# A change to a kernel

A Trainium2 kernel in raw Bass. Each change is traced through the code before it is run; then its result is given, and at the end why.

## The inputs

From the reference program:

~~~python
D_MODEL = 2048
BATCH = 1
SEQ = 256
DEPTH = 1
DEC_BATCH = 8
DEC_SEQ = 1
PAST_LEN = 2048
PAGE_SIZE = 128
EPS = 1e-6
MIX_WIDTH = D_MODEL
GLA_WIDTH = MIX_WIDTH // 2
GDN_WIDTH = MIX_WIDTH - GLA_WIDTH
GLA_HEADS = 4
GLA_DV = GLA_WIDTH // GLA_HEADS
GLA_DK = GLA_DV // 2
GLA_KW = GLA_HEADS * GLA_DK
GLA_GATE_RANK = 16
GLA_GATE_TEMP = 16.0
GDN_HEADS = 8
GDN_DV = GDN_WIDTH // GDN_HEADS
GDN_DK = GDN_DV
GDN_KW = GDN_HEADS * GDN_DK
GDN_VW = GDN_HEADS * GDN_DV
GDN_CONV_DIM = 2 * GDN_KW + GDN_VW
CONV_W = 4
CHUNK = 64
N_MEM = 256
XA_HEADS = 4
XA_HD = D_MODEL // XA_HEADS
D_FF = ((8 * D_MODEL + 767) // 768) * 256
IN_SIZES = (GLA_KW, GLA_KW, GLA_WIDTH, GLA_WIDTH, GLA_GATE_RANK, GDN_CONV_DIM, GDN_VW, GDN_HEADS, GDN_HEADS)
IN_COLS = sum(IN_SIZES)
kernel_name = "hybrid_gla_gdn_memory_decoder"
~~~

The reference program's inputs, by name, type and shape:

~~~text
x_prompt: float32 [1, 256, 2048]
x_sample: float32 [8, 1, 2048]
mem_prompt: float32 [1, 256, 2048]
cache_mem_k: float32 [1, 8, 256, 4, 512]
cache_mem_v: float32 [1, 8, 256, 4, 512]
state_gla: float32 [1, 8, 4, 128, 256]
state_gdn: float32 [1, 8, 8, 128, 128]
state_conv: float32 [1, 8, 3, 3072]
g_mix: float32 [1, 2048]
w_in: float32 [1, 2048, 7200]
gla_w_gate2: float32 [1, 16, 512]
gla_b_gate: float32 [1, 512]
gla_g_out: float32 [1, 256]
gdn_conv_w: float32 [1, 4, 3072]
gdn_a_log: float32 [1, 8]
gdn_dt_bias: float32 [1, 8]
gdn_g_out: float32 [1, 128]
w_out: float32 [1, 2048, 2048]
g_xattn: float32 [1, 2048]
g_mem: float32 [1, 2048]
xa_w_q: float32 [1, 2048, 2048]
xa_w_k: float32 [1, 2048, 2048]
xa_w_v: float32 [1, 2048, 2048]
xa_w_o: float32 [1, 2048, 2048]
g_ffn: float32 [1, 2048]
ffn_w_gate: float32 [1, 2048, 5632]
ffn_w_up: float32 [1, 2048, 5632]
ffn_w_down: float32 [1, 5632, 2048]
g_final: float32 [2048]
~~~

## The kernel

This version passes the check below. Parts that the changes do not touch are left out, as marked.

~~~python
from contextlib import ExitStack
import concourse.bass as bass
from concourse import mybir
F32 = mybir.dt.float32
R32 = mybir.dt.float32r
U32 = mybir.dt.uint32
ACT = mybir.ActivationFunctionType
ALU = mybir.AluOpType
AX_X = mybir.AxisListType.X
ds = bass.ds
P = 128
D = 2048
KT = D // P
T = 256
NB = 8
TT = T + NB
NC = T // P
EPS = 1e-6
GH, GDK, GDV = 4, 128, 256
HB = 8
RANK = 16
CT = 3 * HB
# ... lines 23 to 40 left out
class Phase:
    def __init__(self, name, slots, k, s0, u0, t0):
        self.name, self.slots, self.k, self.s0, self.u0, self.t0 = name, slots, k, s0, u0, t0
        self.down = k == DK_
        self.loops = slots // 2
# ... lines 46 to 48 left out
def plan():
    runs = [("strip", 1, KT), ("gdn", 12, KT), ("gla", 8, KT), ("r", 4, KT), ("z", 4, KT), ("w_out", 8, KT), ("x_q", 8, KT),
# ... lines 51 to 54 left out
    for name, slots, k in runs:
        out[name] = Phase(name, slots, k, s, u, t)
        s += slots
        u += 1 if name == "strip" else 2 * slots
        t += 1 if name == "strip" else slots if k == DK_ else 2 * slots
    return out
def build(nc, a, o):
    PH = plan()
    LAST = PH["dn1"]
    with ExitStack() as ctx:
# ... lines 65 to 69 left out
        def place(name, shape, dt, at=None):
            n = 4
            for d in shape[1:]:
                n *= d
            if at is None:
                at = Here.at
                Here.at += (n + 31) // 32 * 32
            return nc.alloc_sbuf_tensor_at(name, shape, dt, offset=at)
        cols = place("cols", [P, 87], F32)
        convw = place("convw", [P, CW * CT], F32)
        ident = place("ident", [P, P], F32)
        ones = place("ones", [P, P], F32)
        tri = place("tri", [P, P], F32)
        levels = place("levels", [P, LEVELS, P], F32)
        consts = place("consts", [P, 2], F32)
# ... lines 85 to 87 left out
        sq = place("sq", [P, 2, TT], F32)
# ... lines 89 to 96 left out
        act_hi = place("act_hi", [P, KT, TT], R32)
        act_lo = place("act_lo", [P, KT, TT], R32)
        M0 = Here.at
        cv = place("cv", [P, CT, TT], F32)
        gla = place("gla", [P, 32, TT], F32)
        S0 = Here.at
        strip = place("strip", [P, TT], F32)
        tail = place("tail", [P, 11, CT], F32)
        pre = place("pre", [P, 2, CW - 1 + TT], F32)
        G0 = Here.at
        cst = place("cst", [P, CT, 3 * NB], F32)
        cacc = place("cacc", [P, 2, TT], F32)
        B0 = Here.at
# ... lines 110 to 112 left out
        cwrows = place("cwrows", [CW * CT, P], F32, C0 + 512)
        crows = place("crows", [3 * NB, CT * P], F32, C0 + 1024)
        UNIT = 16 * P * 4
        gE = [place(f"gE{b}", [P, GH, T], F32, C0 + 4096 * b) for b in range(2)]
        gst = place("gst", [P, NB, GH, GDV], F32, C0 + UNIT)
        A1 = C0 + UNIT + 32768
        gq = [place(f"gq{b}", [P, GH, T], F32, A1 + 8192 * b) for b in range(2)]
        gk = [place(f"gk{b}", [P, GH, T], F32, A1 + 8192 * b + 4096) for b in range(2)]
        gb = place("gb", [P, GH, T], F32, A1 + 16384)
        gsc = place("gsc", [P, GH * NC, P], F32, A1 + 20480)
        gkd = place("gkd", [P, GH, T], F32, A1)
        gkdt = place("gkdt", [P, GH * NC, P], F32, A1 + 4096)
        gqd = place("gqd", [P, GH, P], F32, A1 + 8192)
        gs1 = place("gs1", [P, GH, GDV], F32, B0 + 8192)
        gsf = place("gsf", [P, GH, GDV], F32, B0 + 12288)
        gz = place("gz", [P, GH, TT], F32, B0)
        gaz = place("gaz", [P, GH, TT], F32, B0 + 4224)
        w2 = place("w2", [RANK, GH * GDK], F32, B0 + 8448)
        tails = place("tails", [4 * CT, 3, P], F32, B0 + 10496)
        gvt = place("gvt", [P, NC, GH * GDV], F32, B0)
        gvrow = place("gvrow", [NB, GH * GDV], F32, A1 + 12288)
        ges = place("ges", [P, GH, NB], F32, G0)
        gqe = place("gqe", [P, GH, NB], F32, G0 + 128)
        gkq = place("gkq", [P, GH, NB], F32, G0 + 256)
        gks = place("gks", [P, GH, NB], F32, G0 + 384)
        gel = place("gel", [P, GH, 1], F32, G0 + 512)
        got = place("got", [P, 8, NB], F32, G0 + 544)
        U = place("U", [P, 16, P], F32, C0)
        Tm = place("Tm", [P, 16, P], F32, C0 + UNIT)
        Y = place("Y", [P, 16, P], F32, C0 + 2 * UNIT)
        Bt = place("Bt", [P, 16, P], F32, C0 + 3 * UNIT)
        Lt = place("Lt", [P, 16, P], F32, C0 + 4 * UNIT)
# ... lines 145 to 151 stand in the diff
        nw = place("nw", [P, HB, P], F32, B0 + 8192)
        bs1 = place("bs1", [P, HB, P], F32, B0 + 12288)
        uu = place("uu", [P, 16, P], F32, S0)
        bsf = place("bsf", [P, HB, P], F32, B0)
        urow = place("urow", [HB * NB, P], F32, B0 + 4096)
        sbc = place("sbc", [P, 2, NB * HB], F32, B0 + 4608)
        sdiag = place("sdiag", [NB, 2, NB, HB], F32, C0 + 8 * UNIT)
        skq = place("skq", [P, NB, HB], F32, C0 + 8 * UNIT + 512)
        su = place("su", [P, NB, HB], F32, B0 + 5888)
        so = place("so", [P, NB, HB], F32, B0 + 6144)
        skq2 = place("skq2", [P, NB, HB], F32, B0 + 6400)
        nsq = gla[:, 8:16, :]
# ... lines 164 to 180 left out
        sc_s = sq[:, 0, 0:2 * NB * XH].rearrange("p (m n) -> p m n", m=2)
        pT_s = sq[:, 0, 2 * NB * XH:4 * NB * XH].rearrange("p (m n) -> p m n", m=2)
        sc_b = sq[:, 0, 4 * NB * XH:4 * NB * XH + 2 * XH].rearrange("p (m h) -> p m h", m=2)
        p_s = sq[0:NB * XH, 1, 0:NM]
        window = sq[:, 0, 5 * NB * XH:7 * NB * XH - 1]
# ... lines 186 to 195 left out
        ps = ctx.enter_context(nc.psum_tensor("ps", [P, 8, 512], F32))
# ... lines 197 to 229 left out
        gla_done = sem("gla_done")
# ... lines 231 to 245 left out
        conv_done = sem("conv_done")
# ... lines 247 to 302 left out
        def products(pe, ph, i, u, hi, lo, k0=0):
            b, n = (ph.u0 + u) % 2, ph.u0 + 4 * i + u
            t = ph.t0 + ph.per * i + (u % 2 if ph.down else u)
            first = not ph.down or u < 2
            last = not ph.down or u >= 2
            if first:
                pe.wait_ge(acc_free, t + (3 if ph.narrow else 1))
            pe.wait_ge(lo_split, n + 1 + LO_CREDIT)
            kk = k0 + (DK_ * (u // 2) if ph.down else 0)
            for k in range(ph.k):
                for m, (w, v) in enumerate(((w_lo, hi), (w_hi, lo), (w_hi, hi))):
                    mm = pe.matmul(ps[:, acc(ph, u), 0:ph.cols], w[b][:, k, :], v[:, kk + k, 0:ph.cols],
                                   start=first and k == 0 and m == 0,
                                   stop=last and k == ph.k - 1 and m == 2)
            mm.then_inc(units_done, 1)
        def acc(ph, u):
            return (ph.t0 + (u % 2 if ph.down else u)) % 4
        def phase_pe(pe, ph, hi, lo):
            with pe.Fori(0, ph.loops) as i:
                for u in range(4):
                    products(pe, ph, i, u, hi, lo)
# ... lines 324 to 335 left out
        N = {}
# ... lines 337 to 346 left out
        def W(eng, name, n):
            eng.wait_ge(N[name], n)
# ... lines 349 to 352 left out
        def dve_take(dve):
            R = rstd[:, :]
            def residual(ph, i, u, base, gain):
                n = i * 2 + (u - 2) if ph.down else i * 4 + u
                tile_wait(dve, ph, i, u)
                dve.tensor_tensor(x[:, ds(n, 1), :], x[:, ds(n, 1), :], out_of(ph, u), ALU.add).then_inc(x_ready, 1)
                dve.wait_ge(x_ready, n + base + KT + 1)
                if gain is not None:
                    g = cols[:, ds(n + gain, 1)]
                    dve.tensor_scalar(act_hi[:, ds(n, 1), :], x[:, ds(n, 1), :], g, None, ALU.mult).then_inc(x_split, 1)
                    dve.wait_ge(x_split, n + base + 1)
                    dve.scalar_tensor_tensor(out=act_lo[:, ds(n, 1), :], in0=x[:, ds(n, 1), :], scalar=g,
                                             in1=act_hi[:, ds(n, 1), :], op0=ALU.mult, op1=ALU.subtract)\
                       .then_inc(acc_free, 1)
            def scaled(dst, r):
                def f(ph, i, u):
                    tile_wait(dve, ph, i, u)
                    dve.tensor_tensor(dst[:, ds(i * 4 + u, 1), 0:ph.cols], out_of(ph, u), r, ALU.mult)\
                       .then_inc(acc_free, 1)
                return f
            def gdn(ph, i, u):
# ... lines 374 to 376 left out
                dve.wait_ge(conv_done, i * 4 + u + 1)
                dve.tensor_tensor(pre[:, b, 3:3 + TT], out_of(ph, u), R, ALU.mult).then_inc(acc_free, 1)
                dve.wait_ge(acc_free, ph.t0 + n + 1 + ACC_CREDIT)
                for j in range(CW):
                    w = convw[:, ds(n + j * CT, 1)]
                    for dst, src in ((cacc[:, b, 0:T], pre[:, b, j:j + T]),
                                     (cacc[:, b, T:TT], cst[:, ds(n, 1), j * NB:(j + 1) * NB] if j < CW - 1
# ... lines 384 to 391 left out
            def gate_up(half):
                def f(ph, i, u):
# ... lines 394 to 405 left out
                    dve.tensor_copy(ff_hi[:, ds(n, 1), :], f_s[:, b, :]).then_inc(gate_in, 1)
                    dve.wait_ge(gate_in, 2 * c + 2)
                    dve.tensor_tensor(ff_lo[:, ds(n, 1), :], f_s[:, b, :], ff_hi[:, ds(n, 1), :], ALU.subtract)\
                       .then_inc(ff_split, 1)
                return f
            def down(last):
                def f(ph, i, u):
# ... lines 413 to 416 left out
                    ins = dve.tensor_tensor(x[:, ds(n, 1), :], x[:, ds(n, 1), :], out_of(ph, u), ALU.add)
# ... lines 418 to 421 left out
        G2 = [a["gla_w_gate2"][0], a["gla_b_gate"][0]]
# ... lines 423 to 427 left out
        def heads_of(bank):
            return ps[:, bank, :].rearrange("p (u t) -> p u t", u=4)
# ... lines 430 to 435 left out
        def _(sp):
# ... lines 437 to 440 left out
                sp.dma_start(grows[r0:r0 + n, :], src.rearrange("(r p) -> r p", p=P)).then_inc(rows_landed, 16)
            sp.dma_start(cwrows[:, :], a["gdn_conv_w"][0].rearrange("j (t p) -> (j t) p", p=P)).then_inc(rows_landed, 16)
            sp.dma_start(crows[:, :], a["state_conv"][0].rearrange("b j c -> (b j) c")).then_inc(crows_landed, 16)
            sp.dma_start(xrows[:, :, :], a["x_prompt"][0].rearrange("(c p) d -> p c d", p=P)).then_inc(xrows_landed, 16)
            sp.dma_start(xsrow[:, :], a["x_sample"].rearrange("b s d -> (b s) d")).then_inc(xrows_landed, 16)
            load(sp, PH["strip"], 0, 0)
            sp.dma_start(w2[:, :], G2[0]).then_inc(scalars_landed, 16)
            sp.dma_start(dtb[:, :], a["gdn_dt_bias"][0].partition_broadcast(P)).then_inc(scalars_landed, 16)
            sp.dma_start(alog[:, :], a["gdn_a_log"][0].partition_broadcast(P)).then_inc(scalars_landed, 16)
            sp.dma_start(o["conv_s"][0][:, 0:CW - 2, :], a["state_conv"][0][:, 1:CW - 1, :]).then_inc(outs, 16)
            def stream(name):
                ph = PH[name]
                with sp.Fori(0, ph.loops) as i:
                    for j in range(2):
                        load(sp, ph, i, j)
            stream("gdn")
            stream("gla")
            stream("r")
            stream("z")
            for j in range(2):
                load(sp, PH["w_out"], 0, j)
            sp.wait_ge(units_done, PH["w_out"].u0 + UNIT_CREDIT)
            sp.dma_start(gst[:, :, :, :], a["state_gla"][0].rearrange("b h k v -> k b h v")).then_inc(N["sstate_landed"], 16)
            W(sp, "tails_copied", 3)
            sp.dma_start(o["conv_p"][0, 0].rearrange("j (t p) -> (j t) p", p=P), tails[0:3 * CT, 0, :]).then_inc(tails_out, 16)
            for b in range(NB):
                sp.dma_start(o["conv_s"][0][b, CW - 2].rearrange("(t p) -> t p", p=P),
                             tails[(b % 4) * CT:(b % 4 + 1) * CT, 1 + b // 4, :]).then_inc(tails_out, 16)
# ... lines 469 to 483 left out
            def rest(name, first):
                ph = PH[name]
                if first:
                    with sp.Fori(1, ph.loops) as i:
# ... lines 488 to 496 left out
            def key_cache(b, h):
                sp.dma_start(kc[h][:, :, :], a["cache_mem_k"][0][ds(b, 1), :, h, :].rearrange("o (m p) d -> p (o m) d", p=P))\
                  .then_inc(kc_landed[h], 16)
            def store_rows(dst, c0, n):
                return sp.dma_start(o[dst][0, 0].rearrange("(c p) h d -> p c (h d)", p=P)[:, :, ds(c0, n)],
                                    vm[:, :, ds(c0, n)])
            for name, b0 in (("mem_k", 0), ("mem_v", NB // 2)):
# ... lines 504 to 517 left out
                with sp.Fori(1, ph.loops) as i:
# ... lines 519 to 551 left out
        def _(pool):
# ... lines 553 to 571 left out
            def squares(k, waits, src, width):
# ... lines 573 to 578 left out
                with pool.Fori(0, KT // 2) as i:
                    for b in range(2):
                        n = i * 2 + b
                        waits(n)
                        pool.tensor_tensor(sq[:, b, 0:width], src[:, ds(n, 1), 0:width], src[:, ds(n, 1), 0:width],
                                           ALU.mult).then_inc(sq_ready, 1)
                        pool.wait_ge(sq_ready, n + base + 1)
                        pool.tensor_tensor(ssq[:, 0:width], ssq[:, 0:width], sq[:, b, 0:width], ALU.add)\
# ... lines 587 to 623 left out
            with pool.Fori(0, KT // 2) as i:
                for b in range(2):
                    n = i * 2 + b
                    W(pool, "m_turned", n + 1)
                    pool.tensor_copy(mt[b], mrows[:, :, ds(i * 2 * P + b * P, P)]).then_inc(mt_ready, 1)
                    pool.wait_ge(m_squared, n + 1 + 2)
                    pool.wait_ge(ssq_ready, n + 2 * KT)
                    pool.tensor_tensor(ssq[:, 0:NM], ssq[:, 0:NM], sq[:, b, 0:NM], ALU.add).then_inc(ssq_ready, 1)
            with pool.Fori(0, KT // 2) as i:
                for b in range(2):
                    pool.wait_ge(acc_free, i * 2 + (PH["mem_k"].t0 + b + 1 + ACC_CREDIT))
                    pool.tensor_copy(kT[:, ds(i * 2 + b, 1), :], vt[b]).then_inc(k_kept, 1)
# ... lines 636 to 640 left out
        def _(pe):
            def turn(dst, src):
                return pe.transpose(dst, src, ident[0:src.shape[0], 0:src.shape[0]])
            def sum_squares(k, width):
                pe.wait_ge(ssq_ready, KT * k)
                pe.matmul(ps[:, 7, 0:width], ones[:, :], ssq[:, 0:width], start=True, stop=True).then_inc(sum_ready, 1)
# ... lines 647 to 649 left out
            turn(ps[:, 4, P:P + CW * CT], cwrows[:, :])
            pe.wait_ge(crows_landed, 16)
            for t in range(CT):
# ... lines 653 to 660 left out
                    turn(ps[:, W4 + k % 4, c * P:(c + 1) * P], xrows[:, c, k * P:(k + 1) * P])
                turn(ps[:, W4 + k % 4, T:TT], xsrow[:, k * P:(k + 1) * P]).then_inc(x_turned, 1)
            pe.wait_ge(x_taken, KT)
# ... lines 664 to 670 stand in the diff
            for c in range(NC):
                turn(ps[:, 0, c * P:(c + 1) * P], strip[:, c * P:(c + 1) * P])
            turn(ps[0:NB, 0, 2 * P:3 * P], strip[:, T:TT])
            pe.wait_ge(conv_done, CT + 2)
            for g, (j0, nj) in enumerate(((0, 3), (3, 4), (7, 4))):
                mm = turn(ps[0:nj * CT, 1, g * P:(g + 1) * P], tail[:, j0:j0 + nj, :].rearrange("p j t -> p (j t)"))
            mm.then_inc(N["turned"], 1)
            pe.wait_ge(scalars_landed, 16 * 3)
            for h in range(GH):
                mm = pe.matmul(ps[:, 4 + h, 0:TT], w2[:, h * P:(h + 1) * P], strip[0:RANK, :], start=True, stop=True)
            mm.then_inc(N["gla_pre"], 1)
            W(pe, "gdn_g", 1)
            for c in range(NC):
                pe.matmul(ps[:, 2, c * HB:(c + 1) * HB], tri[:, :], sm(G_)[:, :, c], start=True, stop=True)
                mm = pe.matmul(ps[:, 2, (2 + c) * HB:(3 + c) * HB], ones[:, :], sm(G_)[:, :, c], start=True, stop=True)
# ... lines 686 to 688 left out
            for n in range(NC * 8):
                c, t = n // 8, n % 8
                mm = turn(unit_ps(4, n), gla[:, 8 + t, c * P:(c + 1) * P])
            mm.then_inc(N["gla_turned"], 1)
            for l in range(LEVELS):
                qs, ks = (gla[:, 0:GH, :], gla[:, GH:2 * GH, :]) if l == 0 else (gq[l % 2], gk[l % 2])
# ... lines 695 to 707 left out
            for t in range(8):
                mm = turn(ps[0:NB, 2 + t // 4, (t % 4) * P:(t % 4 + 1) * P], gla[:, 8 + t, T:TT])
            mm.then_inc(N["gla_turned"], 1)
            W(pe, "gla_tok", 8)
            for h in range(GH):
                pe.matmul(ps[:, h // 2, (h % 2) * GDV:(h % 2 + 1) * GDV], gkdt[:, 2 * h, :],
                          gvt[:, 0, h * GDV:(h + 1) * GDV], start=True, stop=True)
# ... lines 715 to 723 left out
            for h in range(GH):
                mm = pe.matmul(ps[:, h // 2, (h % 2) * GDV:(h % 2 + 1) * GDV], gkdt[:, 2 * h + 1, :],
                               gvt[:, 1, h * GDV:(h + 1) * GDV], start=True, stop=True)
# ... lines 727 to 730 left out
            pe.matmul(ps[:, 4, 0:GH * NB], ones[:, :], gkq[:, :, :].rearrange("p h b -> p (h b)"), start=True, stop=True)
            for b in range(NB):
# ... lines 733 to 739 left out
                bank = (0, 2, 6)[b % 3]
                for m in range(2):
                    mm = pe.matmul(ps[:, bank + m, :], ident[0:NB, b:b + 1].broadcast_to([NB, P]),
# ... lines 743 to 776 stand in the diff
                    tok = slice(c * P, (c + 1) * P)
                    at_n = slice(n * P, (n + 1) * P)
                    pe.matmul(ps[:, b0, at_n], sm(G_)[:, h, c:c + 1].broadcast_to([P, P]), tri[:, :], start=True, stop=True)
                    pe.matmul(ps[:, b0 + 1, at_n], sm(BETA)[:, h, c:c + 1].broadcast_to([P, P]), ident[:, :],
                              start=True, stop=True)
                    pe.matmul(ps[:, b0 + 2, at_n], cv[:, 8 + h, tok], cv[:, 8 + h, tok], start=True, stop=True)
                    mm = pe.matmul(ps[:, b0 + 3, at_n], cv[:, 8 + h, tok], cv[:, h, tok], start=True, stop=True)
# ... lines 784 to 827 left out
            for m in range(2):
                pe.matmul(ps[:, 2, m * 64:(m + 1) * 64], ones[0:NB, :],
                          sdiag[:, m, :, :].rearrange("p b h -> p (b h)"), start=True, stop=True)
            pe.matmul(ps[:, 2, 2 * 64:3 * 64], ones[:, :], skq[:, :, :].rearrange("p b h -> p (b h)"), start=True, stop=True)
            def on_state(b):
                for h in range(HB):
                    n = b * HB + h
                    mm = pe.matmul(ps[:, 3, 2 * n:2 * n + 2], bst[:, b, h, :], cv[:, h:h + 9:8, T + b],
# ... lines 836 to 848 left out
            for g in range(2):
                W(pe, "gdn_e3", g + 1)
                for n in range(4):
                    h = 4 * g + n
                    pe.matmul(unit_ps(4 + g, n), bs1[:, h, :], cv[:, h, P:T], start=True, stop=False)
# ... lines 854 to 866 left out
            for g in range(16):
# ... lines 868 to 874 left out
                if g == 3:
                    W(pe, "norm_sq", 2)
                    for t in range(HB):
                        if t >= 4:
                            W(pe, "norm_rb", GH + 1 + t - 3)
                        pe.matmul(ps[:, (0, 1, 2, 7)[t % 4], 0:TT], ones[:, :], nsq[:, t, :], start=True, stop=True)\
                          .then_inc(N["norm_sum"], 1)
# ... lines 882 to 967 left out
            phase_pe(pe, PH["x_o"], ow_hi, ow_lo)
            sum_squares(4, TT)
            for half in range(2):
                pe.wait_ge(acc_free, PH[f"gu{half}"].t0 + ACC_CREDIT)
                phase_pe(pe, PH[f"gu{half}"], act_hi, act_lo)
                pe.wait_ge(ff_split, HALF_K * (half + 1))
                phase_pe(pe, PH[f"dn{half}"], ff_hi, ff_lo)
# ... lines 975 to 986 left out
        MX, SUM, REC = 0, 1, 2
        SCALE = XD ** -0.5
        @block.scalar
        def _(act):
            def split(ph, i, u):
                split_hi(act, ph, i, u)
            def rms(k, width, n):
                act.wait_ge(sum_ready, k)
                act_link(act, act.activation(rstd[:, 0:width], ps[:, 7, 0:width], ACT.Ln, scale=1.0 / n,
                                             bias=consts[:, 0:1]))
                act.activation(rstd[:, 0:width], rstd[:, 0:width], ACT.Exp, scale=-0.5).then_inc(rstd_ready, 1)
            def none(ph, i, u):
                pass
            def gdn_take(ph, i, u):
                n = i * 4 + u
# ... lines 1002 to 1007 stand in the diff
                    v = gla[:, ds(i * 4 + (16 + t0 + u), 1), :]
                    act.activation(v, v, ACT.Silu).then_inc(N["silu_g"], 1)
                return f
# ... lines 1011 to 1014 left out
            def memory_squares(i, u):
                W(act, "m_turned", i * 4 + u + 1 + 2)
                act.wait_ge(ssq_ready, i * 4 + (u + 2 * KT - 1))
                act.activation(sq[:, u % 2, 0:NM], ps[:, W4 + u % 2, 0:NM], ACT.Square).then_inc(m_squared, 1)
            def run(name, take, nxt, before=None):
                ph = PH[name]
                with act.Fori(0, ph.loops - 1) as i:
                    for u in range(4):
                        if before is not None:
                            before(i, u)
                        split(ph, i, u + 2) if u < 2 else split(ph, i + 1, u - 2)
                        take(ph, i, u)
                i = ph.loops - 1
                for u in range(4):
                    if before is not None:
                        before(i, u)
                    if u < 2:
                        split(ph, i, u + 2)
                    elif nxt is not None:
                        split(PH[nxt], 0, u - 2)
                    take(ph, i, u)
            act.wait_ge(dve_credit, 1)
            act.wait_ge(cols_turned, 1)
            split(PH["strip"], 0, 0)
            split(PH["gdn"], 0, 0)
            act.wait_ge(consts_ready, 1)
# ... lines 1041 to 1047 stand in the diff
            act.wait_ge(scalars_landed, 16 * 3)
            W(act, "scalars", 1)
            act_link(act, act.activation(sm(SP_), sm(TMP), ACT.Exp, scale=-1.0))
            act_link(act, act.activation(sm(SP_), sm(SP_), ACT.Ln, bias=c1))
            act.activation(sm(EB), sm(DB), ACT.Exp, scale=-1.0)
            act.activation(sm(EAL)[:, :, 0], alog[:, :], ACT.Exp).then_inc(N["scalars"], 1)
            act.wait_ge(N["turned"], 1)
            for g, rows in enumerate((3 * CT, 4 * CT, 4 * CT)):
                act.activation(tails[0:rows, g, :], ps[0:rows, 1, g * P:(g + 1) * P], ACT.Copy).then_inc(N["tails_copied"], 1)
            W(act, "gla_dec", 1)
            act_link(act, act.activation(gaz[:, :, :], gaz[:, :, :], ACT.Exp, scale=-1.0))
            act.activation(gaz[:, :, :], gaz[:, :, :], ACT.Ln, bias=c1).then_inc(N["gla_exp"], 1)
            W(act, "gdn_scal", 1)
            act.activation(sm(EG1), sm(GC), ACT.Exp)
            act.activation(sm(KD), sm(GD), ACT.Exp)
            act.activation(sm(EGL), sm(GL), ACT.Exp).then_inc(N["gdn_scal"], 1)
            W(act, "gla_la", 1)
            act.activation(ges[:, :, :], gz[:, :, T:TT], ACT.Exp).then_inc(N["gla_bgate"], 1)
            for l in range(1, LEVELS):
                W(act, "gla_dec", l + 1)
                act.activation(gE[l % 2][:, :, :], gE[l % 2][:, :, :], ACT.Exp).then_inc(N["gla_exp"], 1)
# ... lines 1069 to 1076 left out
            act.activation(gE[0][:, :, :], gE[0][:, :, :], ACT.Exp)
            act.activation(gE[1][:, :, 0:P], gb[:, :, P:T], ACT.Exp)
            act.activation(gel[:, :, :], gb[:, :, T - 1:T], ACT.Exp).then_inc(N["gla_exp"], 1)
# ... lines 1080 to 1089 left out
            for b in range(NB):
                W(act, "gla_smm", b + 1)
                for h in range(GH):
# ... lines 1093 to 1125 stand in the diff
                    if l == 2:
                        act.wait_ge(N["state_out"], 32)
                    act.activation(Y[:, 4 * g:4 * g + 4, :], heads_of(g), ACT.Copy).then_inc(N["y_copied"], 1)
            act.wait_ge(N["state_out"], 32)
            for g in range(2):
                W(act, "gdn_f1", g + 1)
                act.activation(nw[:, 4 * g:4 * g + 4, :], heads_of(g), ACT.Copy, scale=-1.0)
                act.activation(uu[:, 8 * g:8 * g + 8:2, :], heads_of(2 + g), ACT.Copy).then_inc(N["gdn_e1"], 1)
            for g in range(2):
                W(act, "gdn_f2", g + 1)
                act.activation(bs1[:, 4 * g:4 * g + 4, :], heads_of(4 + g), ACT.Copy)
                act.activation(cv[:, 4 * g:4 * g + 4, 0:P], heads_of(6 + g), ACT.Copy).then_inc(N["gdn_e2"], 1)
# ... lines 1138 to 1145 left out
            act.activation(nsq, cv[:, 0:8, :], ACT.Square).then_inc(N["norm_sq"], 1)
            for t in range(HB):
                W(act, "norm_sum", GH + t + 1)
                act.activation(nsq[:, t, :], ps[:, (0, 1, 2, 7)[t % 4], 0:TT], ACT.Ln, bias=consts[:, 0:1], scale=1.0 / P)\
                   .then_inc(N["norm_rb"], 1)
            W(act, "norm_rb", GH + 1 + HB)
            act.activation(nsq, nsq, ACT.Exp, scale=-0.5).then_inc(N["norm_rb"], 1)
            act.wait_ge(o_gated, 1)
            for c in range(4):
                if c == 2:
                    W(act, "gdn_surow", 16)
                act.activation(ow_hi[:, 4 * c:4 * c + 4, :], gla[:, 16 + 4 * c:20 + 4 * c, :], ACT.Copy).then_inc(o_hi, 1)
# ... lines 1158 to 1161 left out
            run("w_out", none, "x_q")
            rms(2, TT, D)
            run("x_q", none, "mem_k", memory_squares)
# ... lines 1165 to 1167 left out
            def sample_queries(b0):
                def f(i, u):
                    if u == 0:
                        act.wait_ge(s_kept, i + b0 + 1)
                        act.activation(qc_hi[:, :].unsqueeze(2), q[:, :, ds(i + (T + b0), 1)], ACT.Copy).then_inc(qc_ready, 1)
                return f
            def rows(b0):
                def f(ph, i, u):
# ... lines 1176 to 1180 left out
                    act.activation(vm[:, :, ds(i * 4 * P + u * P, P)],
# ... lines 1182 to 1184 left out
            run("mem_k", rows(0), "mem_v", sample_queries(0))
            run("mem_v", rows(NB // 2), "x_o", sample_queries(NB // 2))
            def exponentials(h):
                W(act, "att_max", h + 1)
                for c in range(NC):
                    ins = act.activation(pr[:, h, c * NM:(c + 1) * NM], ps[:, h, c * NM:(c + 1) * NM], ACT.Exp, scale=SCALE,
                                         bias=small[:, MX, 2 * h + c:2 * h + c + 1],
                                         accum_out=small[:, SUM, 2 * h + c:2 * h + c + 1])
                ins.then_inc(N["att_exp"], 1)
            def first_values(b):
                act.wait_ge(vc_landed[b % 2], 16 * (b // 2 + 1))
                W(act, "s_pT", 1)
                for h in range(XH):
                    v = vc[b % 2][:, 0, h * XD:(h + 1) * XD]
                    act.activation(v, v, ACT.Copy, scale=pT_s[:, 0, b * XH + h:b * XH + h + 1]).then_inc(v_first, 1)
            W(act, "s_sm", 1)
            act.activation(p_s, ps[0:32, 4, 0:NM], ACT.Exp, scale=SCALE, bias=small[0:32, MX, 12:13],
# ... lines 1202 to 1215 left out
            run("x_o", none, "gu0")
            rms(4, TT, D)
            run("gu0", gate_take, "dn0")
            run("dn0", none, "gu1")
            run("gu1", gate_take, "dn1")
            run("dn1", none, None)
# ... lines 1222 to 1228 left out
        def _(dve):
# ... lines 1230 to 1234 left out
            def run(name, take, nxt):
                ph = PH[name]
                with dve.Fori(0, ph.loops - 1) as i:
                    for u in range(4):
                        take(ph, i, u)
                        split(ph, i, u + 2) if u < 2 else split(ph, i + 1, u - 2)
                i = ph.loops - 1
                for u in range(4):
                    take(ph, i, u)
                    if u < 2:
                        split(ph, i, u + 2)
                    elif nxt is not None:
                        split(PH[nxt], 0, u - 2)
# ... lines 1248 to 1253 left out
            dve.memset(strip[:, 0:1], 0.0).then_inc(units_done, UNIT_CREDIT)
            dve.memset(strip[:, 1:2], 0.0).then_inc(lo_split, LO_CREDIT)
            dve.memset(strip[:, 2:3], 0.0).then_inc(acc_free, ACC_CREDIT)
            dve.memset(strip[:, 3:4], 0.0).then_inc(conv_done, 2)
# ... lines 1258 to 1263 stand in the diff
            dve.memset(strip[:, 5:6], 0.0).then_inc(N["s_dot"], 2)
            dve.memset(strip[:, 6:7], 0.0).then_inc(N["kv_copied"], 2)
            dve.memset(small[:, :, :], 0.0).then_inc(dve_credit, 1)
            dve.wait_ge(cols_turned, 1)
            dve.tensor_copy(cols[:, :], ps[:, 4, 0:87]).then_inc(cols_ready, 1)
            dve.tensor_copy(convw[:, :], ps[:, 4, P:P + CW * CT]).then_inc(cols_ready, 1)
# ... lines 1270 to 1274 left out
            for k in range(KT):
# ... lines 1276 to 1278 left out
                halves_of(k, src, GAIN_MIX, act_hi, act_lo, x_taken)
            split(PH["strip"], 0, 0)
# ... lines 1281 to 1283 left out
            tile_wait(dve, PH["strip"], 0, 0)
            dve.tensor_tensor(strip[:, :], ps[:, 0, 0:TT], rstd[:, :], ALU.mult).then_inc(acc_free, 1)
            split(PH["gdn"], 0, 1)
# ... lines 1287 to 1293 stand in the diff
            for dst, c0 in ((DA, 112), (DB, 120)):
                dve.tensor_copy(sm(dst)[:, :, 0:2], ps[:, 0, 0:256].rearrange("p (c h) -> p h c", h=P)[:, c0:c0 + HB, :])
                ins = dve.tensor_copy(sm(dst)[0:NB, :, 2], ps[0:NB, 0, 2 * P + c0:2 * P + c0 + HB])
# ... lines 1297 to 1324 left out
            link(dve.tensor_scalar(gla[:, 0:GH, :], gla[:, 0:GH, :], GDK ** -0.5, None, ALU.mult))
            for h in range(GH):
                for c in range(NC):
                    tok = slice(c * P, (c + 1) * P)
                    ins = dve.tensor_tensor_scan(gb[:, h, tok], ones[:, :], gz[:, h, tok], 0.0, ALU.mult, ALU.add)
# ... lines 1330 to 1357 left out
            for l in range(1, LEVELS):
# ... lines 1359 to 1365 left out
                dve.tensor_tensor(halves(gq[l % 2][:, :, :], m)[:, :, :, 1, :], halves(gla[:, 0:GH, 0:T], m)[:, :, :, 1, :],
                                  e[:, :, :, 1, :], ALU.mult)
                dve.tensor_tensor(halves(gk[l % 2][:, :, :], m)[:, :, :, 0, :],
                                  halves(gla[:, GH:2 * GH, 0:T], m)[:, :, :, 0, :],
# ... lines 1370 to 1377 left out
            dve.tensor_tensor(gkd[:, :, :], gla[:, GH:2 * GH, 0:T], gE[0][:, :, :], ALU.mult)
            dve.tensor_tensor(gqd[:, :, :], gla[:, 0:GH, P:T], gE[1][:, :, 0:P], ALU.mult).then_inc(N["gla_dec"], 1)
            W(dve, "gla_bgate", 1)
            dve.tensor_tensor(gqe[:, :, :], gla[:, 0:GH, T:TT], ges[:, :, :], ALU.mult)
            dve.tensor_tensor(gkq[:, :, :], gla[:, 0:GH, T:TT], gla[:, GH:2 * GH, T:TT], ALU.mult)
            dve.tensor_copy(gks[:, :, :], gla[:, GH:2 * GH, T:TT]).then_inc(N["gla_qe"], 1)
            W(dve, "gla_mm", 1)
            for m in range(2):
                ins = dve.tensor_copy(gla[:, 4 * m:4 * m + 4, 0:P], heads_of(4 + m))
            ins.then_inc(N["gla_out"], 1)
            W(dve, "gla_mm", 2)
            for m in range(2):
                ins = dve.tensor_copy(gla[:, 4 * m:4 * m + 4, P:T], heads_of(6 + m))
            ins.then_inc(N["gla_out"], 1)
            W(dve, "gla_s", 1)
            for h in range(GH):
                ins = dve.scalar_tensor_tensor(out=gsf[:, h, :], in0=gs1[:, h, :], scalar=gel[:, h, :],
                                               in1=ps[:, h // 2, (h % 2) * GDV:(h % 2 + 1) * GDV], op0=ALU.mult, op1=ALU.add)
            ins.then_inc(N["gla_out"], 1)
            for b in range(NB):
                W(dve, "gla_bc", b + 1)
                W(dve, "gla_sc", b + 1)
                bank = (0, 2, 6)[b % 3]
                for h in range(GH):
                    ins = dve.scalar_tensor_tensor(out=gst[:, b, h, :],
                                                   in0=ps[:, bank + h // 2, (h % 2) * GDV:(h % 2 + 1) * GDV],
# ... lines 1404 to 1407 left out
            link(dve.tensor_tensor(got[:, :, :].rearrange("p (h e) b -> p h e b", e=2),
                                   gla[:, 8:16, T:TT].rearrange("p (h e) b -> p h e b", e=2),
                                   ps[:, 4, 0:32].rearrange("p (h b) -> p h b", h=GH).unsqueeze(2).broadcast_to([P, GH, 2, NB]),
# ... lines 1411 to 1421 stand in the diff
                return v.rearrange("p (h c) d -> p h c d", c=2)
            for g in range(4):
                W(dve, "gdn_turned", g + 1)
# ... lines 1425 to 1442 left out
            dve.tensor_tensor(cv[:, 0:HB, P:T], cv[:, 0:HB, P:T], EG[:, :, :], ALU.mult)
# ... lines 1444 to 1453 left out
            dve.tensor_tensor(skq[:, :, :], on_samples(cv[:, 0:8, T:TT]), on_samples(cv[:, 8:16, T:TT]), ALU.mult)\
               .then_inc(N["gdn_sx"], 1)
            def gla_gate(p):
                for j in (2 * p, 2 * p + 1):
                    ins = dve.scalar_tensor_tensor(out=gla[:, j, :], in0=gla[:, j, :],
                                                   scalar=cols[:, GAIN_GLA + j % 2:GAIN_GLA + j % 2 + 1], in1=nsq[:, p, :],
                                                   op0=ALU.mult, op1=ALU.mult)
                link(ins)
                v = gla[:, 16 + 2 * p:18 + 2 * p, :]
                dve.tensor_tensor(v, v, gla[:, 2 * p:2 * p + 2, :], ALU.mult).then_inc(gla_gated, 1)
# ... lines 1464 to 1469 left out
            for l in range(2, LEVELS):
# ... lines 1471 to 1479 left out
                if l < 2 + GH:
                    W(dve, "norm_rb", GH + 1)
                    W(dve, "silu_g", 16)
                    gla_gate(l - 2)
            for g in range(2):
                W(dve, "gdn_f4", g + 1)
                dve.tensor_copy(cv[:, 4 * g:4 * g + 4, P:T], heads_of(4 + g)).then_inc(N["gdn_e4"], 1)
# ... lines 1487 to 1495 left out
            link(dve.tensor_tensor(su[:, :, :], on_samples(cv[:, 16:24, T:TT]), su[:, :, :], ALU.subtract))
# ... lines 1497 to 1499 left out
            dve.tensor_tensor(on_samples(cv[:, 0:8, T:TT]), so[:, :, :], skq2[:, :, :], ALU.add).then_inc(N["gdn_sval"], 1)
# ... lines 1501 to 1516 left out
            dve.tensor_tensor(gla[:, 24:32, :], gla[:, 24:32, :], cv[:, 0:8, :], ALU.mult).then_inc(o_gated, 1)
# ... lines 1518 to 1529 left out
            def query_and_memory(ph, i, u):
# ... lines 1531 to 1535 left out
                dve.tensor_scalar(ow_hi[:, ds(n, 1), 0:NM], src, g, None, ALU.mult).then_inc(N["m_ready"], 1)
# ... lines 1537 to 1541 left out
            def memory_and_scores(b0):
                def f(ph, i, u):
# ... lines 1544 to 1558 left out
                    if u == 3:
                        W(dve, "s_dot", i * 4 + (4 * b0 + u + 1 + 2))
                        dve.tensor_copy(sc_s[:, :, ds(i * 4 + 4 * b0, 4)], sc_b).then_inc(s_kept, 1)
# ... lines 1562 to 1650 left out
~~~

## The check

Each version is built for the chip and then run in the instruction-level simulator with its race detector on. The run must end, and the outputs must be finite and agree with the reference within bounds. A version can fail by a data race, a semaphore race, a deadlock, NaN or inf, wrong values, a read of memory that it has not written, or a refusal by the build. The simulator fills memory that was never written with NaN and refuses most reads of bytes that still belong to an earlier tile. The race detector takes semaphore waits and drains, with what follows from them, as order. Queue order serves between TensorE's matmuls and transposes, except in the row-tile case below; on another engine it does not order a compute instruction's write after an earlier compute instruction's read, whatever the distance. It also counts as data races, when nothing orders them, two engines on one PSUM bank and 32-partition quadrant, reads included; two matmuls from different row tiles of one tiling mode into one bank and quadrant; and two Pool instructions in which different Q7 cores both read or both write the same 16 partitions, the cores being counted from each operand's start partition. A wait on an engine's compute instruction covers its earlier compute instructions. Most reads of SBUF or PSUM bytes last written under another tensor's name are refused, padding included.

## Change 1, to the kernel above

~~~diff
--- before.py
+++ after.py
@@ -145,7 +145,7 @@
         QK = place("QK", [P, 16, P], F32, C0 + 5 * UNIT)
         ktok = place("ktok", [P, 16, P], F32, C0 + 6 * UNIT)
         vb = place("vb", [P, 16, P], F32, C0 + 7 * UNIT)
-        sqb = place("sqb", [P, 16, TT], F32, A1)
+        rlen = place("rlen", [P, 16, TT], F32, B0 - 8 * TT)
         bst = place("bst", [P, NB, HB, P], F32, C0 + UNIT)
         EG = place("EG", [P, HB, P], F32, B0)
         kbg = place("kbg", [P, HB, P], F32, B0 + 4096)
@@ -664,7 +664,14 @@
             sum_squares(1, TT)
             products(pe, PH["strip"], 0, 0, act_hi, act_lo)
             phase_pe(pe, PH["gdn"], act_hi, act_lo)
-            phase_pe(pe, PH["gla"], act_hi, act_lo)
+            ph = PH["gla"]
+            with pe.Fori(0, ph.loops) as i:
+                for u in range(4):
+                    products(pe, ph, i, u, act_hi, act_lo)
+                    W(pe, "gdn_sq", i * 4 + u + 1)
+                    W(pe, "gdn_ln", i * 4 + u + 1)
+                    pe.matmul(ps[:, 4 + u % 2, 0:TT], ones[:, :], sq[:, u % 2, :], start=True, stop=True)\
+                      .then_inc(N["gdn_sum"], 1)
             phase_pe(pe, PH["r"], act_hi, act_lo)
             phase_pe(pe, PH["z"], act_hi, act_lo)
             pe.wait_ge(acc_free, PH["w_out"].t0 + ACC_CREDIT)
@@ -743,34 +750,29 @@
                                    gvrow[:, m * 512:(m + 1) * 512], start=True, stop=True)
                 mm.then_inc(N["gla_bc"], 1)
             W(pe, "gla_srow", NB)
-            for t in range(16):
-                W(pe, "gdn_sq", t // 4 + 1)
-                if t >= 4:
-                    W(pe, "gdn_ln", t - 3)
-                pe.matmul(ps[:, t % 4, 0:TT], ones[:, :], sqb[:, t, :], start=True, stop=True).then_inc(N["gdn_sum"], 1)
-            W(pe, "norm_sq", 1)
-            for t in range(GH):
-                pe.matmul(ps[:, 4 + t, 0:TT], ones[:, :], nsq[:, 2 * t, :], start=True, stop=False)
-                pe.matmul(ps[:, 4 + t, 0:TT], ones[:, :], nsq[:, 2 * t + 1, :], start=False, stop=True)\
-                  .then_inc(N["norm_sum"], 1)
             W(pe, "gdn_normed", 4)
             for g in range(4):
                 if g >= 2:
                     W(pe, "gdn_ktok", g - 1)
                     W(pe, "gdn_vb", g - 1)
-                if g == 1:
-                    W(pe, "norm_rb", GH)
                 for t in range(2):
                     for n in range(4):
                         h, c = 2 * g + n // 2, n % 2
                         mm = turn(ps[:, 4 * (g % 2) + t, n * P:(n + 1) * P], cv[:, 8 + 8 * t + h, c * P:(c + 1) * P])
                 mm.then_inc(N["gdn_turned"], 1)
+            W(pe, "norm_sq", 1)
+            for t in range(GH):
+                bank = (2, 3, 6, 7)[t]
+                pe.matmul(ps[:, bank, 0:TT], ones[:, :], nsq[:, 2 * t, :], start=True, stop=False)
+                pe.matmul(ps[:, bank, 0:TT], ones[:, :], nsq[:, 2 * t + 1, :], start=False, stop=True)\
+                  .then_inc(N["norm_sum"], 1)
             for g in range(4):
                 if g >= 2:
                     W(pe, "gdn_lt", g - 1)
                 else:
                     W(pe, "gdn_ktok", g + 3)
                     W(pe, "gdn_vb", g + 3)
+                    W(pe, "norm_rb", 2 * g + 2)
                 b0 = 4 * (g % 2)
                 for n in range(4):
                     h, c = 2 * g + n // 2, n % 2
@@ -1002,6 +1004,13 @@
                 act.wait_ge(conv_ready, 4 * n + 4)
                 act.activation(tail[:, :, ds(n, 1)], pre[:, u % 2, T:T + 11].unsqueeze(2), ACT.Copy)
                 act.activation(cv[:, ds(n, 1), :], cacc[:, u % 2, :], ACT.Silu).then_inc(conv_done, 1)
+            def length_squares(i, u):
+                W(act, "gdn_sum", i * 4 + u + 1)
+                act.activation(sq[:, u % 2, :], cv[:, ds(i * 4 + u, 1), :], ACT.Square).then_inc(N["gdn_sq"], 1)
+            def length_log(ph, i, u):
+                W(act, "gdn_sum", i * 4 + u + 1 + 2)
+                act.activation(rlen[:, ds(i * 4 + u, 1), :], ps[:, 4 + u % 2, 0:TT], ACT.Ln, bias=consts[:, 0:1])\
+                   .then_inc(N["gdn_ln"], 1)
             def output_gate(t0):
                 def f(ph, i, u):
                     act.wait_ge(acc_free, ph.t0 + 4 * i + u + 1 + ACC_CREDIT)
@@ -1041,7 +1050,9 @@
             rms(1, TT, D)
             split(PH["gdn"], 0, 1)
             run("gdn", gdn_take, "gla")
-            run("gla", none, "r")
+            run("gla", length_log, "r", length_squares)
+            W(act, "gdn_ln", KT + 2)
+            act.activation(rlen[:, :, :], rlen[:, :, :], ACT.Exp, scale=-0.5).then_inc(N["gdn_ln"], 1)
             run("r", output_gate(0), "z")
             run("z", output_gate(8), None)
             c1 = consts[:, 1:2]
@@ -1093,33 +1104,23 @@
                     ins = act.activation(gst[:, b, h, :], gst[:, b, h, :], ACT.Copy, scale=ges[:, h, b:b + 1])
                 ins.then_inc(N["gla_sc"], 1)
             W(act, "gla_bc", NB)
-            for t in range(4):
-                act.activation(sqb[:, 4 * t:4 * t + 4, :], cv[:, 4 * t:4 * t + 4, :], ACT.Square).then_inc(N["gdn_sq"], 1)
             act.wait_ge(gla_done, 1)
             act.activation(nsq, gla[:, 0:8, :], ACT.Square).then_inc(N["norm_sq"], 1)
-            for t in range(16):
-                W(act, "gdn_sum", t + 1)
-                act.activation(sqb[:, t, :], ps[:, t % 4, 0:TT], ACT.Ln, bias=consts[:, 0:1]).then_inc(N["gdn_ln"], 1)
-            for t in range(GH):
-                W(act, "norm_sum", t + 1)
-                act.activation(nsq[:, t, :], ps[:, 4 + t, 0:TT], ACT.Ln, bias=consts[:, 0:1], scale=1.0 / GDV)\
-                   .then_inc(N["norm_rb"], 1)
-            for t in range(4):
-                W(act, "gdn_ln", 4 * t + 4)
-                act.activation(sqb[:, 4 * t:4 * t + 4, :], sqb[:, 4 * t:4 * t + 4, :], ACT.Exp, scale=-0.5)\
-                   .then_inc(N["gdn_ln"], 1)
-            W(act, "norm_rb", GH)
-            act.activation(nsq[:, 0:GH, :], nsq[:, 0:GH, :], ACT.Exp, scale=-0.5).then_inc(N["norm_rb"], 1)
-            W(act, "gdn_normed", 4)
             for g in range(4):
                 W(act, "gdn_turned", g + 1)
                 act.activation(ktok[:, 4 * g:4 * g + 4, :], heads_of(4 * (g % 2)), ACT.Copy).then_inc(N["gdn_ktok"], 1)
+            for t in range(GH):
+                W(act, "norm_sum", t + 1)
+                act.activation(nsq[:, t, :], ps[:, (2, 3, 6, 7)[t], 0:TT], ACT.Ln, bias=consts[:, 0:1], scale=1.0 / GDV)\
+                   .then_inc(N["norm_rb"], 1)
             for g in range(4):
                 W(act, "gdn_dmin", g + 1)
                 W(act, "gdn_pair", g + 1)
                 act.activation(EG[:, 2 * g:2 * g + 2, :],
                                ps[:, 4 * (g % 2), :].rearrange("p (h c t) -> p h c t", h=2, c=2)[:, :, 1, :], ACT.Exp)
                 act.activation(QK[:, 4 * g:4 * g + 4, :], QK[:, 4 * g:4 * g + 4, :], ACT.Exp).then_inc(N["gdn_dexp"], 1)
+            W(act, "norm_rb", GH)
+            act.activation(nsq[:, 0:GH, :], nsq[:, 0:GH, :], ACT.Exp, scale=-0.5).then_inc(N["norm_rb"], 1)
             for l in range(2, LEVELS):
                 for g in range(4):
                     W(act, "y_done", 4 * (l - 2) + g + 1)
@@ -1258,6 +1259,8 @@
             dve.memset(strip[:, 4:5], 0.0).then_inc(m_taken, 2)
             dve.memset(strip[:, 10:11], 0.0).then_inc(m_squared, 2)
             dve.memset(strip[:, 11:12], 0.0).then_inc(s_kept, 1)
+            dve.memset(strip[:, 12:13], 0.0).then_inc(N["gdn_sum"], 2)
+            dve.memset(strip[:, 13:14], 0.0).then_inc(N["gdn_ln"], 2)
             dve.memset(strip[:, 7:8], 0.0).then_inc(N["m_turned"], 2)
             dve.memset(strip[:, 8:9], 0.0).then_inc(N["kv_turned"], 2)
             dve.memset(strip[:, 9:10], 0.0).then_inc(k_kept, 2)
@@ -1287,7 +1290,16 @@
             run("gdn", gdn, "gla")
             run("gla", scaled(gla, rstd[:, :]), "r")
             run("r", scaled(gla[:, 16:24, :], rstd[:, :]), "z")
+            def lengths(t):
+                v = cv[:, 4 * t:4 * t + 4, :]
+                dve.scalar_tensor_tensor(out=v, in0=v, scalar=P ** -0.5 if t < 2 else 1.0, in1=rlen[:, 4 * t:4 * t + 4, :],
+                                         op0=ALU.mult, op1=ALU.mult).then_inc(N["gdn_normed"], 1)
+            W(dve, "gdn_ln", KT + 2 + 1)
+            lengths(0)
+            lengths(1)
             run("z", scaled(gla[:, 24:32, :], rstd[:, :]), None)
+            lengths(2)
+            lengths(3)
             def b3(v, n):
                 return v.unsqueeze(1).broadcast_to([P, n, P])
             W(dve, "turned", 1)
@@ -1411,11 +1423,6 @@
                                    ALU.mult))
             dve.tensor_tensor(gla[:, 0:8, T:TT], got[:, :, :], ps[:, 5, 0:64].rearrange("p (j b) -> p j b", b=NB), ALU.add)\
                .then_inc(gla_done, 1)
-            for t in range(4):
-                W(dve, "gdn_ln", 16 + t + 1)
-                v = cv[:, 4 * t:4 * t + 4, :]
-                dve.scalar_tensor_tensor(out=v, in0=v, scalar=P ** -0.5 if t < 2 else 1.0, in1=sqb[:, 4 * t:4 * t + 4, :],
-                                         op0=ALU.mult, op1=ALU.mult).then_inc(N["gdn_normed"], 1)
             def of_units(k, g):
                 return sm(k)[:, 2 * g:2 * g + 2, 0:2].unsqueeze(3).broadcast_to([P, 2, 2, P])
             def four(v):
~~~

### Trace

1. The diff, in order.
- `sqb` at A1 goes; `rlen` [P,16,TT] appears at `B0 - 8 * TT`.
- PE phase "gla": each unit gains a wait on `gdn_sq`, a wait on `gdn_ln` and a ones-matmul into bank 4 + u%2, incrementing `gdn_sum`.
- PE after the sample states: the 16 length matmuls go; the norm matmuls move behind the `gdn_turned` transposes, into banks 2, 3, 6, 7. `norm_rb` waits move.
- ACT: `length_squares` (cv to sq) and `length_log` (PSUM to rlen) enter `run("gla")`, and one Exp over rlen follows. The late squares, logs and exps go; the norm Ln follows the ktok copies.
- DVE: credits of 2 on `gdn_sum` and `gdn_ln`; `lengths(0..3)` around the z run; the old scaling loop goes.

2. Semaphore counts in the gla phase. With n = 4i+u, PE waits `gdn_sq` n+1 and `gdn_ln` n+1.
- n=0: `gdn_ln` 1 is met by the credit 2. ACT's Square 0 waits `gdn_sum` 1, also met by the credit. PE runs matmul 0 and `gdn_sum` becomes 3; `length_log` waits 3.
- n=7: Square waits 8, which is 6 matmuls (0 to 5), so sq[1] is free of matmul 5. PE waits `gdn_ln` 8, which is six logs (0 to 5), so bank 5 is free.
- n=15: the log waits `gdn_sum` 18 = 2+16. After it `gdn_ln` is 18 = KT+2, met; the Exp makes 19 and DVE waits KT+3 = 19.

The counts agree.

3. Can PE, ACT and DVE lock up there? ACT at n does Square n, split n+2, then log n. PE needs split n (done two trips back) and Square n before matmul n. DVE takes tile n and then splits its share. `products` n needs no later log than n-2. No cycle appears in the printed lines.

4. Is the Square's read of cv ordered after the Silu that wrote it? Silu of cv[n] increments `conv_done`; DVE waits on that for later tiles before its `conv_ready` increments, which ACT waits on. For cv 0 to 15 of 24 tiles this chain closes well before the gla phase.

5. Where does rlen lie? One slot is 264*4 = 1056 bytes and 8*TT = 2112, so rlen runs from B0-2112 to B0-2112+16896 = B0+14784. `cacc` is 2*1056 = 2112 bytes just below B0, so slots 0 and 1 lie exactly on cacc. Does the write of rlen[0] race with ACT's own last Silu reads of cacc? Log 0 waits for matmul 0, which waited on `gdn_sq` 1 from Square 0; a wait on Square 0 covers ACT's earlier Silus. Ordered.

6. What else sits in B0 to B0+14784 at that time? `gz` (B0) and `gaz` (B0+4224) come after z, with the gates. `tails` (B0+10496) is written by ACT after `W(act, "scalars", 1)`. Then `w2 = place("w2", [RANK, GH * GDK], F32, B0 + 8448)`: 512*4 = 2048 bytes, B0+8448 to B0+10496, partitions 0 to 15. Slot 10 of rlen starts at B0-2112+10560 = B0+8448, precisely w2's first byte. Slots 10 and 11 cover B0+8448 to B0+10560, on all 128 partitions. So rlen[10] and rlen[11] write over all of w2.

7. When is w2 written and read? `sp.dma_start(w2[:, :], G2[0]).then_inc(scalars_landed, 16)` is issued just after the strip load, before `stream("gdn")`. PE reads it after z: `pe.wait_ge(scalars_landed, 16 * 3)` and then `pe.matmul(ps[:, 4 + h, 0:TT], w2[:, h * P:(h + 1) * P], strip[0:RANK, :] ...)`. No printed line loads it again. So log 10 and log 11 (i=2, u=2 and 3), then the Exp over all of rlen, fall between the load and the use.

8. Is the DMA's write ordered with ACT's write of rlen[10]? ACT's only printed wait on `scalars_landed` is `act.wait_ge(scalars_landed, 16 * 3)`, after `run("z", ...)`. The semaphores ACT has met by log 10 stem from weight loads, PE, DVE and Pool. The Trainium skill's DMA page states that completion is not FIFO per issuing engine and that the order an author has is the full completion semaphore. The two writes to partitions 0 to 15 are likely unordered: a data race, at trip i=2 of the gla phase. Were it somehow ordered, PE's later read would find bytes last written under rlen's name.

9. The removed PE block: which waits went with it? Before, PE touched banks 4 to 7 only after `W(pe, "norm_sq", 1)`, raised by ACT after `act.wait_ge(gla_done, 1)`, and turn g=1 also waited on `norm_rb`. Now the turns come first: g=0 into banks 0 and 1, g=1 into banks 4 and 5. For g=1 the only waits in front are `gla_srow` NB and `gdn_normed` 4, and `gdn_normed` was filled around z. DVE's `got` and `gla_done` instructions read `ps[:, 4, 0:32]` and `ps[:, 5, 0:64]` at the end of its state part. The increment of `gla_srow` is in left-out lines. Unless it follows the `gla_done` instruction, PE writes banks 4 and 5 against DVE's reads; the skill's PSUM page makes such a pair a collision. A second likely race, later in time.

10. The moved norm matmuls into banks 2, 3, 6, 7: `norm_sq` 1 implies `gla_done`, which covers DVE's earlier reads of those banks. In the pair loop g=0 needs `norm_rb` 2 (banks 2, 3 logged) and g=1 needs 4 (banks 6, 7). Closed. ACT reaches those logs after the ktok copies, which do not wait on the norms, so no deadlock.

11. Operands: Ln from PSUM to SBUF on ACT, fp32 matmuls of 264 columns in one bank, and DVE's two-tensor SBUF product from partition 0 are all legal.

12. Weighing: the overlap of rlen[10..11] with w2 is certain by address, and its likely conflict with the DMA's write is met in the gla phase, before PE could read the overwritten weights and before the bank 4/5 question. The forecast is a data race, with a refused read of w2 as the next candidate.

Verdict before the run: it fails with a data race (chance of passing: 4 in 100).

### Result

The version read memory that it had not written, or went out of bounds.

~~~text
RuntimeError: Attempt to read data for sbuf tensor w2_98 (id: 55) accessed memory that's potentially conflicting with
  - rlen_116 (line 77, 
~~~

## Trying a fix

Steps 6 and 7 found it: the cut message names `w2_98` as the tensor read and `rlen_116` as the conflicting one, whose slots 10 and 11 cover w2. The two need disjoint bytes; `cst`, dead after gdn, lets `rlen` slide down, and w2 moves above it.

~~~diff
--- before.py
+++ after.py
@@ -128,5 +128,5 @@
         gz = place("gz", [P, GH, TT], F32, B0)
         gaz = place("gaz", [P, GH, TT], F32, B0 + 4224)
-        w2 = place("w2", [RANK, GH * GDK], F32, B0 + 8448)
+        w2 = place("w2", [RANK, GH * GDK], F32, B0 + 12480)
         tails = place("tails", [4 * CT, 3, P], F32, B0 + 10496)
         gvt = place("gvt", [P, NC, GH * GDV], F32, B0)
@@ -146,5 +146,5 @@
         ktok = place("ktok", [P, 16, P], F32, C0 + 6 * UNIT)
         vb = place("vb", [P, 16, P], F32, C0 + 7 * UNIT)
-        rlen = place("rlen", [P, 16, TT], F32, B0 - 8 * TT)
+        rlen = place("rlen", [P, 16, TT], F32, G0)
         bst = place("bst", [P, NB, HB, P], F32, C0 + UNIT)
         EG = place("EG", [P, HB, P], F32, B0)
~~~

`G0` is B0-4416, so `rlen` ends at B0+12480, where w2 now begins and runs to B0+14528, inside the span that `gsf` later uses. ACT's last `conv_ready` wait covers DVE's reads of `cst`. The removed waits leave the bank 4 and 5 question of step 9, and an order for DVE's later write of `gz` over `rlen` is likely but unprinted. An unprinted early tile at w2's new bytes is a smaller risk. Chance of passing: 57 in 100.

The patched version failed with a data race.

~~~text
PsumBankConflict: PSUM bank conflict (core 0): PE WRITE(ps) and the earlier DVE READ(ps) both use PSUM bank 4, partitions 0-31, and nothing orders them: the earlier instruction is DVE instruction #500 and engine PE is only synchronized with DVE instructions through #499. Two engines may not access one 2048-byte PSUM bank within the same 32-partition quadrant at the same time, reads included and whether or not their bytes overlap (here partitions 0-127 on DVE and 0-127 on PE): the bank is one single-ported RAM per partition and the hardware does not arbitrate. On trn2 the NEFF runs to completion and NRT reports TRAINIUM_NC_ERROR_TYPE_PSUM_COLLISION (NRT_EXEC_COMPLETED_WITH_ERR, code 1004), a colliding read can return corrupted data and a colliding Activation or DVE write is mostly dropped; measured for every pairing of a PE write, an Activation read or write and a DVE read or write in one block, clean across quadrants and across banks. Order the two with a semaphore wait, or put them on different banks. (neuron-cc's scheduler fences such pairs, in a pass concourse does not run; Tile s
~~~

### A second try, on top of the first

The `w2` fault is gone; another one that it hid now shows, the one step 9 suspected. The message names a PE write and the earlier DVE instruction #500, a read of bank 4 on partitions 0-127, with PE ordered only through #499. DVE reads `ps[:, 4, 0:32]` in the linked product into `got` and `ps[:, 5, 0:64]` in the add that raises `gla_done`. The transposes of g=1 write banks 4 and 5, behind only `gla_srow` NB and `gdn_normed` 4. The removed `W(pe, "norm_sq", 1)` had carried the order, through ACT's wait on `gla_done`; moving it behind the transposes, with `gdn_normed` now filled around z, set this off. A repair that keeps the banks must order PE after both reads. A direct wait on `gla_done` before the transposes does so without ACT's squares.

~~~diff
--- before.py
+++ after.py
@@ -752,4 +752,5 @@
             W(pe, "gla_srow", NB)
             W(pe, "gdn_normed", 4)
+            pe.wait_ge(gla_done, 1)
             for g in range(4):
                 if g >= 2:
~~~

One increment on `gla_done` comes after DVE's reads of banks 4 and 5, so the wait covers both. DVE needs for it only PE work issued earlier, so no cycle shows, and ACT's wait on the same count is unaffected. The norm matmuls stay behind `norm_sq` 1, the pair loop behind `norm_rb`. What remains is a later race that the early stop hid, such as an overlay once ordered by the removed ACT wait on `gdn_normed`. Chance of passing: 77 in 100.

The patched version passed the check.

The run confirms the new places and that PE's wait orders it behind DVE's reads; no write over `rlen` was reported as racing. The patched version was not run on a chip. Both faults are cured with the overlap of lengths and gla phase kept, but the wait holds more than needed: the g=0 transposes write banks 0 and 1 and had passed without it. Placed at g=1, it would let them run beside DVE's last reads.

## Why change 1 failed

The rule that decides the first fault is the check's: most reads of SBUF bytes last written under another tensor's name are refused. In the kernel before the change nothing wrote there between load and use: `sqb` lay at A1 and was written long after.

The second fault falls under the rule that two engines may not touch one PSUM bank and quadrant without an order, reads included, as the Trainium skill's PSUM page also states. There, ACT raised `norm_sq` only after its wait on `gla_done`, and PE waited on it before its first use of banks 4 to 7 behind the wait on `gla_srow` NB. The increment of `gla_srow` is not printed, but the message shows that it does not follow DVE's last reads: PE is ordered only through #499.

A chip would be harmed by the first fault through the code's own addresses (not run): the gate matmul would take reciprocal lengths as weights.

The trace in hindsight. Steps 6 and 7 reached the cause of the first stop. The wrong turn is the forecast in step 12, which puts step 8's "a data race, at trip i=2" first and has "a refused read of w2 as the next candidate". The overlap is certain; that the detector would report the DMA pair first was assumed. No printed wait orders the two writes, though the left-out lines may hold one. The message reports the read instead.

Step 8's own last sentence held the answer: "PE's later read would find bytes last written under rlen's name". The DMA is issued before all of gdn's weight loads, while slot 10 is written in the third gla trip. With the DMA landed long before, the usual case, the read must be refused, unless a race reported at the two writes stops the run first.

Step 9's second fault was real: the run of the first try stopped at bank 4, and the patched version, with PE waiting on `gla_done`, passes. The step left it open because the increment of `gla_srow` is not printed; the first try noted the question too and left it unmended, which cost that run.

To carry over. When a buffer is re-placed over a region by address, list every tensor written there before the new writes and read after them, and ask which name last wrote the bytes at that read. If a whole live tensor is overwritten, expect the refused read where the two writes are ordered; a write pair that nothing orders would be met first, however far apart the two are. When a wait is moved behind other work, ask which later instructions it alone had ordered, and mend that in the same patch.
